# A change to a kernel

A Trainium2 kernel in Tile. Each change is traced through the code before it is run; then its result is given, and at the end why.

## The inputs

From the reference program:

~~~python
D_MODEL = 1024
BATCH = 1
SEQ = 1024
DEPTH = 2
D_MIX = D_MODEL
DN_HEADS = 4
DN_HEAD_DIM = 128
DN_WIDTH = DN_HEADS * DN_HEAD_DIM
DN_CONV = 4
CHUNK = 64
SC_WIDTH = D_MIX - DN_WIDTH
SC_GROUPS = 4
SC_GROUP_DIM = SC_WIDTH // SC_GROUPS
SC_CONV = 3
D_FF = ((8 * D_MODEL + 3 * 256 - 1) // (3 * 256)) * 256
W_IN_COLS = 4 * DN_WIDTH + 2 * DN_HEADS + 3 * SC_WIDTH
EPS = 1e-6
kernel_name = 'hybrid_gdn_shortconv_swiglu'
_drawn_inputs = setup_inputs
def setup_inputs(seed: int = 0) -> dict:
    key = jax.random.key(seed)
    ks = jax.random.split(key, 16)
    f32 = jnp.float32
    def nrm(k, shape, scale):
        return jax.random.normal(k, shape, f32) * scale
    def gain(k, shape):
        return 1.0 + 0.02 * jax.random.normal(k, shape, f32)
    x = nrm(ks[0], (BATCH, SEQ, D_MODEL), 1.0)
    norm1_g = gain(ks[1], (DEPTH, D_MODEL))
    w_in = nrm(ks[2], (DEPTH, D_MODEL, W_IN_COLS), D_MODEL ** -0.5)
    dn_conv_w = nrm(ks[3], (DEPTH, DN_CONV, 3 * DN_WIDTH), DN_CONV ** -0.5)
    dn_a_log = jnp.log(jax.random.uniform(ks[4], (DEPTH, DN_HEADS), f32, 1.0, 16.0))
    dt = jnp.exp(jax.random.uniform(ks[5], (DEPTH, DN_HEADS), f32, math.log(1e-3), math.log(1e-1)))
    dn_dt_bias = dt + jnp.log(-jnp.expm1(-dt))
    dn_norm_g = gain(ks[6], (DEPTH, DN_HEAD_DIM))
    sc_conv_w = nrm(ks[7], (DEPTH, SC_CONV, SC_WIDTH), SC_CONV ** -0.5)
    sc_norm_g = gain(ks[8], (DEPTH, SC_WIDTH))
    w_out = nrm(ks[9], (DEPTH, D_MIX, D_MODEL), D_MIX ** -0.5)
    norm2_g = gain(ks[10], (DEPTH, D_MODEL))
    ffn_w_gate = nrm(ks[11], (DEPTH, D_MODEL, D_FF), D_MODEL ** -0.5)
    ffn_w_up = nrm(ks[12], (DEPTH, D_MODEL, D_FF), D_MODEL ** -0.5)
    ffn_w_down = nrm(ks[13], (DEPTH, D_FF, D_MODEL), D_FF ** -0.5)
    final_norm_g = gain(ks[14], (D_MODEL,))
    return {'x': x, 'norm1_g': norm1_g, 'w_in': w_in, 'dn_conv_w': dn_conv_w,
            'dn_a_log': dn_a_log, 'dn_dt_bias': dn_dt_bias, 'dn_norm_g': dn_norm_g,
            'sc_conv_w': sc_conv_w, 'sc_norm_g': sc_norm_g, 'w_out': w_out,
            'norm2_g': norm2_g, 'ffn_w_gate': ffn_w_gate, 'ffn_w_up': ffn_w_up,
            'ffn_w_down': ffn_w_down, 'final_norm_g': final_norm_g}
def setup_inputs(seed=0):
    import zlib
    import numpy as np
    out = dict(_drawn_inputs(seed))
    spreads = {}
    factors = {'dn_norm_g': 5.197, 'sc_norm_g': 3.296, 'norm2_g': 3.07, 'final_norm_g': 2.871}
    for name, (base, spread) in spreads.items():
        noise = np.random.default_rng([zlib.crc32(name.encode()), seed]).standard_normal(out[name].shape)
        drawn = base * np.exp(spread * noise) if base else spread * noise
        out[name] = __import__('jax').numpy.asarray(drawn.astype(out[name].dtype))
    for name, factor in factors.items():
        out[name] = (out[name] * factor).astype(out[name].dtype)
    return out
~~~

## The kernel

This version passes the check below. Parts that the changes do not touch are left out, as marked.

~~~python
from contextlib import ExitStack
import concourse.bass as bass
import concourse.tile as tile
from concourse import mybir
from concourse.masks import make_identity
from concourse._compat import with_exitstack
F32 = mybir.dt.float32
F32R = mybir.dt.float32r
I32 = mybir.dt.int32
AF = mybir.ActivationFunctionType
ALU = mybir.AluOpType
AX = mybir.AxisListType
PSUM = bass.MemoryType.PSUM
DRAM = bass.MemoryType.DRAM
P = 128
T = 1024
D = 1024
KD = D // P
HALF = 512
NH = 4
NC = T // P
DFF = 2816
# ... lines 23 to 34 stand in the diff
GJ = 3
NG = 3
def dram_ap(t, offset, dims):
    a = t[:]
    return bass.AP(a.tensor, a.offset + offset, dims)
@with_exitstack
def tile_hybrid(ctx, tc, x, norm1_g, w_in, dn_conv_w, dn_a_log, dn_dt_bias, dn_norm_g,
                sc_conv_w, sc_norm_g, w_out, norm2_g, ffn_w_gate, ffn_w_up, ffn_w_down,
                final_norm_g, out):
    nc = tc.nc
    V, S, G, PE = nc.vector, nc.scalar, nc.gpsimd, nc.tensor
    dma = nc.sync.dma_start
    DEPTH = norm1_g.shape[0]
    const = ctx.enter_context(tc.tile_pool(name="const", bufs=1))
    ring = ctx.enter_context(tc.tile_pool(name="ring", bufs=4))
    hpool = ctx.enter_context(tc.tile_pool(name="hpool", bufs=NHB))
    wp = ctx.enter_context(tc.tile_pool(name="wp", bufs=1))
# ... lines 52 to 58 stand in the diff
        if tag == "h":
            return hpool.tile([P, HALF], dt, tag=tag, name=name)
        if tag == "pre":
            t = prep_.tile([P, 16 + HALF], dt, tag=tag, name=name)
            return t[0:shape[0], 0:shape[-1]] if len(shape) == 2 else t[:, 0:HALF].rearrange("p (c i) -> p c i", i=shape[-1])
        return wp.tile(list(shape), dt, tag=tag, bufs=SB[tag], name=name)
    def ps_(tag, name, shape=(P, HALF)):
        return pp.tile(list(shape), F32, tag=tag, bufs=PS[tag], name=name)
    dram = ctx.enter_context(tc.tile_pool(name="dram", bufs=1, space=DRAM))
    ident = const.tile([P, P], F32, name="ident")
    make_identity(nc, ident)
    ones1 = const.tile([P, 1], F32, name="ones1")
    G.memset(ones1, 1.0)
    tri = const.tile([P, P], F32, name="tri")
    G.memset(tri, 1.0)
    G.affine_select(out=tri, in_=tri, compare_op=ALU.is_ge, fill=0.0, base=0,
                    pattern=[[1, P]], channel_multiplier=-1)
# ... lines 76 to 81 left out
    def c_norm1(l, k):
        return cst1[:, l * 8 + k:l * 8 + k + 1]
# ... lines 84 to 95 left out
    xd = dram.tile([P, KD, T], F32, name="xd")
# ... lines 97 to 110 left out
    def rsqrt(xin, shape, name, stream):
# ... lines 112 to 124 left out
        V.scalar_tensor_tensor(y, t, 1.5 * c, y, ALU.add, ALU.mult)
        return y
    def split_w(view, name, kd=KD, w=P, eng=None, tags=None):
        raw = ring.tile([P, kd, w], F32, tag="raw", bufs=3, name=f"raw_{name}")
        dma(raw, view)
        return split_raw(raw, name, eng, tags)
    def split_raw(raw, name, eng=None, tags=None):
        if tags:
            hi, lo = [sb(t, f"{p}_{name}", list(raw.shape), F32R) for t, p in zip(tags, ("hi", "lo"))]
        else:
            hi = ring.tile(list(raw.shape), F32R, tag="whi", bufs=3, name=f"hi_{name}")
            lo = ring.tile(list(raw.shape), F32R, tag="wlo", bufs=3, name=f"lo_{name}")
# ... lines 137 to 147 stand in the diff
        m = sm.tile([P, 4], F32, tag="rr", bufs=2, name=f"rr_{name}")
        V.tensor_scalar(m, ssq, 1.0 / D, EPS, ALU.mult, ALU.add)
        y = sm.tile([P, 4], F32, tag="rowr", bufs=4, name=f"rowr_{name}")
        V.tensor_copy(y, rsqrt(m, [P, 4], name, stream))
        return y
    def make_h(xs, r, gain, bc, name):
        for c in range(4):
            PE.matmul(bc[:, c * P:(c + 1) * P], lhsT=r[:, c:c + 1].broadcast_to([P, P]), rhs=ident,
                      start=True, stop=True)
        res = []
        for k in range(KD):
            hi, lo = hpair(name, k)
            t = sb("z", f"ht_{name}_{k}")
            V.scalar_tensor_tensor(t, xs(k), gain(k), bc, ALU.mult, ALU.mult)
            S.copy(hi, t)
            (G if k % 2 else V).tensor_tensor(lo, t, hi.bitcast(F32), ALU.subtract)
            res.append((hi, lo))
# ... lines 165 to 171 stand in the diff
        key = (l, name)
        if key not in pre_w:
            pre_w[key] = split_w(w_in[l][:, c0:c0 + w].rearrange("(k p) c -> p k c", p=P), name, w=w)
        return pre_w.pop(key)
    def w_in_early(l):
# ... lines 177 to 183 stand in the diff
        def split():
            both = sm.tile([P, KD, 16], F32R, tag="w_ba", bufs=1, name=f"w_ba{l}")
            S.copy(both[:, :, 0:8], raw)
            G.tensor_tensor(both[:, :, 8:16], raw, both[:, :, 0:8].bitcast(F32), ALU.subtract)
            pre_w[l, "ba"] = both
            for t, name, eng in raws:
                pre_w[l, name] = split_raw(t, name, eng)
        return split
    st1 = sb("rr0", "st1", (n_st1, P))
# ... lines 193 to 199 stand in the diff
    dma(st1[0:DEPTH * 8, :], norm1_g.rearrange("l (k p) -> (l k) p", p=P))
    dma(st1[DEPTH * 8:DEPTH * 16, :], norm2_g.rearrange("l (k p) -> (l k) p", p=P))
    dma(st1[DEPTH * 16:, :], dn_conv_w.rearrange("l j (c p) -> (l j c) p", p=P))
    dma(st2[0:DEPTH, :], dn_norm_g)
    dma(st2[DEPTH:DEPTH * 13, :], sc_conv_w.rearrange("l j (c p) -> (l j c) p", p=P))
    dma(st2[DEPTH * 13:DEPTH * 17, :], sc_norm_g.rearrange("l (c p) -> (l c) p", p=P))
    dma(st2[DEPTH * 17:, :], final_norm_g.rearrange("(k p) -> k p", p=P))
    dma(alog, bass.AP(dn_a_log.tensor, dn_a_log.offset, [[0, P], [NH, DEPTH], [1, NH]]))
    dma(dtb, bass.AP(dn_dt_bias.tensor, dn_dt_bias.offset, [[0, P], [NH, DEPTH], [1, NH]]))
    xp = [[None, None] for _ in range(4)]
    for c in range(4):
        for kk in range(2):
            xp[c][kk] = sb(("k", "q")[kk], f"xp_{c}_{kk}")
            dma(xp[c][kk], x[0, HALF + c * P:HALF + (c + 1) * P, kk * HALF:(kk + 1) * HALF])
# ... lines 214 to 227 stand in the diff
    for st, cst, n in ((st1, cst1, n_st1), (st2, cst2, n_st2)):
        ps = ps_("aux", "cps")
        PE.transpose(ps[:, :n], st, ident[:n, :n])
        V.tensor_copy(cst, ps[:, :n])
    split_early()
# ... lines 233 to 254 stand in the diff
    for t in yd + wd:
        dma(full_ap(t), zero)
    for l in range(DEPTH):
        if True:
            w_l = w_in[l]
            hs = [h0, h1]
            sh4 = [P, 4, P]
            def aux(name, shape=(P, HALF)):
                return ps_("aux", name, shape)
            def fx(name, shape=(P, HALF)):
                return ps_("fx", name, shape)
            def bank(tag):
                return lambda name, shape: ps_(tag, name, shape)
            def wcols(c0, n=P):
                return w_l[:, c0:c0 + n].rearrange("(k p) c -> p k c", p=P)
            beta = sm.tile([P, NC, NH], F32, tag="beta", name=f"beta{l}", bufs=1)
            gcum = sm.tile([P, NC, NH], F32, tag="gcum", name=f"gcum{l}", bufs=1)
            neta = sm.tile([P, NC, NH], F32, tag="neta", name=f"neta{l}", bufs=1)
            ngl = sm.tile([P, NC, NH], F32, tag="ngl", name=f"ngl{l}", bufs=1)
            def ba():
# ... lines 275 to 291 left out
                def st(tag):
                    return sm.tile(sh, F32, tag=f"ba_{tag}", bufs=1, name=f"{tag}{nm}")
# ... lines 294 to 298 left out
                y, w, s, s2, p_ = st("y"), st("w"), st("s"), st("e"), st("p")
# ... lines 300 to 307 left out
                for n in (13, 11, 9, 7, 5, 3, 1):
                    V.tensor_tensor(p_, p_, s2, ALU.mult)
                    V.tensor_scalar(p_, p_, 2.0 / n, None, ALU.add)
                V.tensor_tensor(p_, p_, s, ALU.mult)
                V.scalar_tensor_tensor(y, y, 0.0, p_, ALU.max, ALU.add)
                V.scalar_tensor_tensor(y, y, -1.0, alog[:, l:l + 1, :].broadcast_to(sh), ALU.mult, ALU.mult)
                gps = fx(f"gps{nm}")
                PE.matmul(gps[:, :32], lhsT=tri, rhs=y.rearrange("p c h -> p (c h)"), start=True, stop=True)
                V.tensor_copy(gcum, gps[:, :32].rearrange("p (c h) -> p c h", h=NH))
                gtp = fx(f"gtp{nm}", (32, HALF))
                PE.transpose(gtp[:, :P], gcum.rearrange("p c h -> p (c h)"), ident)
                grow = sm.tile([32, P], F32, tag="grow", bufs=1, name=f"grow{nm}")
                V.tensor_copy(grow, gtp[:, :P])
                dma(gd[:], grow)
# ... lines 322 to 330 stand in the diff
                if key not in halos:
                    halos[key] = sm.tile([P, 3], F32, tag=f"halo{key}", bufs=1, name=f"halo{key}_{l}")
                return halos[key]
            def conv_silu(ps, chan, key, half, dst, name):
                halo = halo_of(key)
                pre = sb("pre", f"pre_{name}", (P, 3 + HALF))
                if half == 0:
                    G.memset(pre[:, 0:3], 0.0)
                else:
                    V.tensor_copy(pre[:, 0:3], halo)
                S.copy(pre[:, 3:], ps)
                y = sb("y", f"y_{name}")
                S.activation(y, ps, AF.Copy, scale=c_conv(l, 3, chan))
                if half == 0:
                    V.tensor_copy(halo, pre[:, HALF:HALF + 3])
                for j in range(3):
                    V.scalar_tensor_tensor(y, pre[:, j:j + HALF], c_conv(l, j, chan), y, ALU.mult, ALU.add)
                th = pre[:, 0:HALF]
                S.activation(th, y, AF.Tanh, scale=0.5)
                V.scalar_tensor_tensor(dst, th, 1.0, y, ALU.add, ALU.mult)
            units = {}
            kvq_w = {}
            def kvq(hd, half, ty):
                c0, ch = {"k": (512, 4), "q": (0, 0), "v": (1024, 8)}[ty]
                if (hd, ty) not in kvq_w:
# ... lines 356 to 362 stand in the diff
                sq = sb("sqp", f"sq{nm}", sh4)
                for c in range(4):
                    S.activation(sq[:, c, :], ps[:, c, :], AF.Square, accum_out=dst[:, c:c + 1])
            def transposed(src, nm, bank):
                t = bank(nm, sh4)
                for c in range(4):
                    PE.transpose(t[:, c, :], src[:, c * P:(c + 1) * P], ident)
# ... lines 370 to 398 stand in the diff
                row = sb("row", f"row_{nm}", sh4)
# ... lines 400 to 432 stand in the diff
                ub = sb("ub", f"ub_{l}_{g}", (np_, B, B))
                yb = sb("yb", f"yb_{l}_{g}", (np_, B, B))
                tb = sb("tb", f"tb_{l}_{g}", (np_, B * B // 4))
                for i in range(4):
                    dma(ub[i * 4 * NB:(i + 1) * 4 * NB], diag_ap(ud[i]))
                G.memset(yb, 0.0)
                G.affine_select(out=yb, in_=yb, compare_op=ALU.not_equal, fill=1.0, base=0,
                                pattern=[[1, B], [-1, B]], channel_multiplier=0)
                for j in range(B - 1):
                    r_, n = j + 1, B - 1 - j
                    t = tb[:, :r_ * n].rearrange("p (r n) -> p r n", n=n)
                    V.tensor_tensor(t, yb[:, :r_, j:j + 1].broadcast_to([np_, r_, n]),
# ... lines 445 to 451 left out
            def merge(hd, half, slot):
                nm = f"{l}_{hd}_{half}"
                U = units[hd, half]["U"]
                Y = sb("Y", f"Y_{nm}", sh4)
                X = sb("X", f"X_{nm}", (P, 4, 64))
                dma(X[0:64], dram_ap(wd[slot], 0, [[128, 64], [USZ, 4], [1, 64]]))
                dma(X[64:96, :, 0:32], dram_ap(wd[slot], 64 * 129, [[128, 32], [USZ, 4], [1, 32]]))
                dma(Y, full_ap(yd[slot]))
                rp = aux(f"rp32_{nm}", (P, 4, 32))
                for c in range(4):
                    for o in (0, 64):
                        i0, i1 = slice(o, o + 32), slice(o + 32, o + 64)
                        PE.matmul(rp[i1, c, :], lhsT=U[i0, c, i1], rhs=X[i0, c, 0:32], start=True, stop=True)
# ... lines 465 to 470 stand in the diff
                        i0, i1 = slice(o, o + 32), slice(o + 32, o + 64)
                        PE.matmul(yp[i0, 0, c, :], lhsT=R[i1, c, :], rhs=Y[i1, c, i1], start=True, stop=True)
                    PE.matmul(yp[32:64, 1, c, :], lhsT=Y[32:64, c, 32:64], rhs=R[32:64, c, :],
                              start=True, stop=True)
# ... lines 475 to 485 stand in the diff
                V.tensor_copy(Y[0:64, :, 64:], yp[0:64])
                units[hd, half]["Y"] = Y
            state = {}
# ... lines 489 to 527 stand in the diff
                    sumsq(op[hd], mo[:, i * 4:i * 4 + 4], f"o_{nm}_{i}")
                    V.tensor_tensor(mo[:, i * 4:i * 4 + 4], mo[:, i * 4:i * 4 + 4], units[hd, half]["s2"][:, h4], ALU.mult)
                V.tensor_scalar(mo, mo, 1.0 / P, EPS, ALU.mult, ALU.add)
                ro = rsqrt(mo, [P, 8], f"ro{nm}", "o")
                for i, hd in enumerate(hds):
                    V.scalar_tensor_tensor(mo[:, i * 4:i * 4 + 4], units[hd, half]["s"][:, h4], 0.5, ro[:, i * 4:i * 4 + 4],
                                           ALU.mult, ALU.mult)
                    on = sb("v2", f"on_{nm}_{i}", sh4)
# ... lines 536 to 541 stand in the diff
                th = sb("pre", f"th_{nm}")
                S.activation(th, ps, AF.Tanh, scale=0.5)
# ... lines 544 to 553 stand in the diff
            def sconv(g):
                w = [split_w(wcols(c0 + g * P), f"{t}sc{l}_{g}") for t, c0 in (("c", 2568), ("h", 3080), ("b", 2056))]
                for half in range(2):
                    nm = f"sc{l}_{g}_{half}"
                    pre = sb("pre", f"pre_{nm}", (P, 3 + HALF))
                    halo = halo_of(f"s{g}")
                    if half == 0:
                        G.memset(pre[:, 0:2], 0.0)
                    else:
                        V.tensor_copy(pre[:, 0:2], halo[:, 0:2])
                    m = pre[:, 2:2 + HALF]
                    S.copy(m, proj(w[0], half, f"c{nm}"))
                    V.tensor_tensor(m, proj(w[1], half, f"h{nm}"), m, ALU.mult)
                    if half == 0:
                        V.tensor_copy(halo[:, 0:2], pre[:, HALF:HALF + 2])
                    y = sb("y", f"y_{nm}")
                    S.activation(y, m, AF.Copy, scale=c_sconv(l, 2, g))
                    for j in range(2):
# ... lines 572 to 578 stand in the diff
                V.tensor_scalar(m, m, 1.0 / P, EPS, ALU.mult, ALU.add)
                r = rsqrt(m, [P, 32], f"r_{nm}", "s")
                rp = fx(f"rt_{nm}", (32, HALF))
                PE.transpose(rp[:, :P], r, ident)
# ... lines 583 to 632 stand in the diff
                if d == 0:
                    S.activation(acc[0], src, AF.Square)
                    return
                sq = sb("z", f"sq_{name}")
                S.activation(sq, src, AF.Square)
                if d + 1 < KD:
                    V.tensor_tensor(acc[0], acc[0], sq, ALU.add)
                else:
                    acc.append(sq)
            def psx(name, shape=(P, HALF)):
                return ps_("fx", name, shape)
# ... lines 644 to 649 left out
            def split(src, tags, name, eng=V):
                res = []
                for tag, p in zip(tags, ("hi", "lo")):
                    nm = f"{p}_{name}"
                    res.append(hpool.tile([P, HALF], F32R, tag="h", name=nm) if tag == "h"
# ... lines 655 to 658 left out
            B = {q: [] for q in QORD}
            cnt = [0, 0, 0]
            class Weights:
# ... lines 662 to 666 left out
                def load(self, i):
                    self.m.append(ring.tile([P, 2 * self.nj, P], F32, tag="raw", bufs=3, name=f"m{i}_{self.name}"))
                    dma(self.m[i], self.view(i))
                def split(self, src, n, qs):
                    hi = ring.tile([P, n * self.nj, P], F32R, tag="whi", bufs=3, name=f"hi{qs[0]}_{self.name}")
                    lo = ring.tile([P, n * self.nj, P], F32R, tag="wlo", bufs=3, name=f"lo{qs[0]}_{self.name}")
# ... lines 673 to 680 left out
                def parts(self):
                    self.load(1)
                    m = self.m
                    s = sb(("yb", "ub")[cnt[0] % 2], f"s_{self.name}", (P, 2 * self.nj, P))
# ... lines 685 to 687 left out
                    s1, s2 = [s.rearrange("p (j s) c -> p s j c", s=2)[:, i] for i in range(2)]
# ... lines 689 to 730 left out
                            V.tensor_tensor(self.u2, ps["P7"], self.u2, ALU.add)
# ... lines 732 to 748 left out
            for half in range(2):
                nm = f"{l}_{half}"
                for i, k in enumerate(korder):
                    oh, ol = hpair(f"o{nm}", i)
                    ot = sb("q", f"ot_{nm}_{k}")
                    dma(ot, od[k][half][:])
                    if k >= 4:
                        rb = sb("kdec", f"rb_{nm}_{k}")
# ... lines 757 to 774 left out
                acc = [sb("pre", f"acc2_{nm}")]
# ... lines 776 to 815 left out
                        t2 = sb(("pre", "y")[j % 2], f"t2_{l}_{j}")
# ... lines 817 to 835 left out
                    G.tensor_tensor(st["P7"], b22, b12, ALU.subtract)
                    G.tensor_tensor(st["P4"], b21, st["P6"], ALU.subtract)
# ... lines 838 to 872 left out
            xT = [[None] * KD, [None] * KD]
# ... lines 874 to 916 left out
            def end(half, acc):
                nonlocal h0, h1
                r = stats(acc[half], f"n1_{l + 1}_{half}")
                if not last_layer:
# ... lines 921 to 928 left out
                    else:
                        h1 = h
                    return
                for c in range(4):
                    ts_ = slice(half * HALF + c * P, half * HALF + (c + 1) * P)
                    tl = slice(c * P, (c + 1) * P)
                    xt = ring.tile([P, D], F32, tag="raw", bufs=3, name=f"xo_{half}_{c}")
# ... lines 936 to 953 left out
            acc = [[sb("pre", f"acc1_{l}_{h}")] for h in range(2)]
# ... lines 955 to 970 left out
def kernel(**inputs):
# ... lines 972 to 977 left out
    arrays, args = {}, []
    for name in _INS:
        a = _np.ascontiguousarray(inputs[name])
        arrays[f"in_{name}_dram"] = a
        args.append(nc.dram_tensor(f"in_{name}_dram", a.shape, _mybir.dt.from_np(a.dtype), kind="ExternalInput").ap())
    for i, (shape, dtype) in enumerate(_OUTS):
        dt = _mybir.dt.from_np(_np.dtype(dtype))
        args.append(nc.dram_tensor(f"out_{i}_dram", shape, dt, kind="ExternalOutput").ap())
# ... lines 986 to 990 left out
~~~

## The check

Each version is built for the chip and then run in the instruction-level simulator with its race detector on. The run must end, and the outputs must be finite and agree with the reference within bounds. A version can fail by a data race, a semaphore race, a deadlock, NaN or inf, wrong values, a read of memory that it has not written, or a refusal by the build. The simulator fills memory that was never written with NaN and refuses most reads of bytes that still belong to an earlier tile. Tile gives a tile its slot at its first write; tiles of one tag take their slots in the order in which the code first writes them, while other ready work may be reordered; a deadlock over slots is found when the kernel is built. The race detector takes semaphore waits and drains, with what follows from them, as order. Queue order serves between TensorE's matmuls and transposes, except in the row-tile case below; on another engine it does not order a compute instruction's write after an earlier compute instruction's read, whatever the distance. It also counts as data races, when nothing orders them, two engines on one PSUM bank and 32-partition quadrant, reads included; two matmuls from different row tiles of one tiling mode into one bank and quadrant; and two Pool instructions in which different Q7 cores both read or both write the same 16 partitions, the cores being counted from each operand's start partition. A wait on an engine's compute instruction covers its earlier compute instructions. Most reads of SBUF or PSUM bytes last written under another tensor's name are refused, padding included.

## Change 1, to the kernel above

~~~diff
--- before.py
+++ after.py
@@ -23,12 +23,13 @@
 NF = DFF // P
 EPS = 1e-6
 BASE = 32
+LAG, TOK_LAG, SC_LAG, INV_LAG, GATE_LAG = 6, 36, 30, 110, 10
 NHB = 32
 QORD = ("P1", "P6", "P5", "P2", "P7", "P3", "P4")
 ADDS = {"P1": (0,), "P6": (), "P5": (1, 3), "P2": (0,), "P7": (2, 3), "P3": (1,), "P4": (2,)}
 BANKS = ("ch0", "ch1", "o0", "o1", "mm", "mm", "aux", "fx")
 BT = {"P1": [("h", "h")] * 4, "P2": [("h", "h")] * 4, "P6": [("h", "h")] * 4, "P5": [("h", "h")] * 4,
-      "P7": [("k", "q")] * 4, "P3": [("kdec", "v2")] * 4, "P4": [("U", "Y"), ("U", "Y"), ("row", "A"), ("v", "A")]}
+      "P7": [("k", "q")] * 4, "P3": [("kdec", "v2")] * 4, "P4": [("U", "Y"), ("U", "Y"), ("row", "A"), ("row", "A")]}
 BT2 = {"P1": [("h", "h")] * 3, "P5": [("h", "h")] * 3, "P2": [("h", "h")] * 3, "P6": [("h", "h")] * 3,
        "P7": [("k", "q")] * 3, "P3": [("kdec", "v2")] * 3, "P4": [("k", "q"), ("kdec", "v2"), ("h", "h")]}
 STG = ("pre", "h", "pre", "h", "pre", "h")
@@ -52,7 +53,7 @@
     prep_ = ctx.enter_context(tc.tile_pool(name="prep", bufs=3))
     sm = ctx.enter_context(tc.tile_pool(name="sm", bufs=2))
     pp = ctx.enter_context(tc.tile_pool(name="pp", bufs=1, space=PSUM))
-    SB = {"y": 2, "z": 4, "k": 4, "v": 1, "q": 4, "row": 1, "eta": 1, "sqp": 1, "kdec": 4, "v2": 4, "U": 4, "A": 4,
+    SB = {"y": 2, "z": 4, "k": 4, "q": 4, "row": 2, "eta": 1, "sqp": 1, "kdec": 4, "v2": 4, "U": 4, "A": 4,
           "Y": 4, "ub": 1, "yb": 1, "tb": 1, "X": 1, "R": 2, "rr0": 1, "rr1": 1, "vn0": 1, "vn1": 1, "St": 6}
     PS = {"mm": 2, "fx": 1, "aux": 1, "ch0": 1, "ch1": 1, "o0": 1, "o1": 1}
     def sb(tag, name, shape=(P, HALF), dt=F32):
@@ -137,11 +138,13 @@
         S.copy(hi, raw)
         (eng or V).tensor_tensor(lo, raw, hi.bitcast(F32), ALU.subtract)
         return hi, lo
-    def mm3(ps, w, m, n):
+    last_mm = [None]
+    def mm3(ps, w, m, n, tick=None):
         for k in range(n):
-            PE.matmul(ps, lhsT=w(k)[0], rhs=m(k)[0], start=k == 0, stop=False)
-            PE.matmul(ps, lhsT=w(k)[0], rhs=m(k)[1], start=False, stop=False)
-            PE.matmul(ps, lhsT=w(k)[1], rhs=m(k)[0], start=False, stop=k == n - 1)
+            for i, j in ((0, 0), (0, 1), (1, 0)):
+                last_mm[0] = PE.matmul(ps, lhsT=w(k)[i], rhs=m(k)[j], start=k + i + j == 0, stop=k + i == n).ins
+                if tick:
+                    tick()
     def hpair(name, k):
         return [hpool.tile([P, HALF], F32R, tag="h", name=f"h{p}_{name}_{k}") for p in ("hi", "lo")]
     def row_r(ssq, name, stream="n"):
@@ -165,7 +168,7 @@
         return res
     def wsl(w):
         return lambda k: (w[0][:, k, :], w[1][:, k, :])
-    XT0 = ["U"] * 4 + ["row", "eta", "v", "sqp"]
+    XT0 = ["U"] * 4 + ["row", "eta", "row", "sqp"]
     XT1 = ["Y"] * 4 + ["A"] * 4
     pre_w = {}
     def w_in_tile(l, c0, name, w=P):
@@ -177,7 +180,7 @@
         raw = sm.tile([P, KD, 8], F32, tag="ba_raw", bufs=1, name=f"raw_ba{l}")
         dma(raw, w_in[l][:, 2048:2056].rearrange("(k p) c -> p k c", p=P))
         raws = []
-        for c0, name, eng in ((512, f"k{l}_0", G), (0, f"q{l}_0", G)):
+        for c0, name, eng in ((512, f"k{l}_0", G), (0, f"q{l}_0", G), (1024, f"v{l}_0", G)):
             t = ring.tile([P, KD, P], F32, tag="raw", bufs=3, name=f"raw_{name}")
             dma(t, w_in[l][:, c0:c0 + P].rearrange("(k p) c -> p k c", p=P))
             raws.append((t, name, eng))
@@ -193,7 +196,8 @@
     st2 = sb("rr1", "st2", (n_st2, P))
     xts = []
     for c in range(4):
-        xt = ring.tile([P, D], F32, tag="raw", bufs=3, name=f"xt_{c}") if c < 3 else sb("ub", f"xt_{c}", (P, D))
+        xt = sb(("ub", "yb")[c], f"xt_{c}", (P, D)) if c < 2 else \
+            ring.tile([P, D], F32, tag=("whi", "wlo")[c - 2], bufs=3, name=f"xt_{c}")
         dma(xt, x[0, c * P:(c + 1) * P, :])
         xts.append(xt)
     split_early = w_in_early(0)
@@ -214,14 +218,17 @@
     XTB = ("ch0", "ch1", "o0", "o1")
     xT = [[sb(XT0[k], f"xT0_{k}") for k in range(KD)], [sb(XT1[k], f"xT1_{k}") for k in range(KD)]]
     ss = sm.tile([P, 4], F32, tag="ss0", name="ss0")
+    s2x = sm.tile([P, 4, 2], F32, tag="ss1", bufs=1, name="ss1_0")
     for c, xt in enumerate(xts):
-        sq = sb("yb", f"sq0_{c}", (P, D))
-        S.activation(sq, xt, AF.Square, accum_out=ss[:, c:c + 1])
+        for kk in range(2):
+            sq = sb("z", f"sq0_{c}_{kk}")
+            S.activation(sq, xt[:, kk * HALF:(kk + 1) * HALF], AF.Square, accum_out=s2x[:, c, kk:kk + 1])
         for kk in range(2):
             ps = ps_(XTB[(c * 2 + kk) % 4], f"xtp_{c}_{kk}", (P, 4, P))
             for k in range(4):
                 PE.transpose(ps[:, k, :], xt[:, (kk * 4 + k) * P:(kk * 4 + k + 1) * P], ident)
             if c == 3 and kk == 0:
+                V.tensor_tensor(ss, s2x[:, :, 0], s2x[:, :, 1], ALU.add)
                 r = row_r(ss, "n1_0_0")
             for k in range(4):
                 V.tensor_copy(xT[0][kk * 4 + k][:, c * P:(c + 1) * P], ps[:, k, :])
@@ -233,22 +240,25 @@
     h0 = make_h(lambda k: xT[0][k], r, lambda k: c_norm1(0, k), ps_("fx", "bc_n1_0_0"), "n1_0_0")
     for k in range(KD):
         dma(xd[:, k, 0:HALF], xT[0][k])
-    s2x = sm.tile([P, 4, 2], F32, tag="ss1", bufs=1, name="ss1_1")
-    for c in range(4):
-        for kk in range(2):
-            sq = sb("z", f"sq1_{c}_{kk}")
-            S.activation(sq, xp[c][kk], AF.Square, accum_out=s2x[:, c, kk:kk + 1])
-            ps = ps_(XTB[(c * 2 + kk) % 4], f"xtp1_{c}_{kk}", (P, 4, P))
-            for k in range(4):
-                PE.transpose(ps[:, k, :], xp[c][kk][:, k * P:(k + 1) * P], ident)
-            for k in range(4):
-                S.copy(xT[1][kk * 4 + k][:, c * P:(c + 1) * P], ps[:, k, :])
-    ss = sm.tile([P, 4], F32, tag="ss0", name="ss0_1")
-    V.tensor_tensor(ss, s2x[:, :, 0], s2x[:, :, 1], ALU.add)
-    r = row_r(ss, "n1_0_1")
-    h1 = make_h(lambda k: xT[1][k], r, lambda k: c_norm1(0, k), ps_("fx", "bc_n1_0_1"), "n1_0_1")
-    for k in range(KD):
-        dma(xd[:, k, HALF:], xT[1][k])
+    def x_half1():
+        s2x = sm.tile([P, 4, 2], F32, tag="ss1", bufs=1, name="ss1_1")
+        for c in range(4):
+            for kk in range(2):
+                sq = sb("z", f"sq1_{c}_{kk}")
+                S.activation(sq, xp[c][kk], AF.Square, accum_out=s2x[:, c, kk:kk + 1])
+                ps = ps_(XTB[(c * 2 + kk) % 4], f"xtp1_{c}_{kk}", (P, 4, P))
+                for k in range(4):
+                    PE.transpose(ps[:, k, :], xp[c][kk][:, k * P:(k + 1) * P], ident)
+                for k in range(4):
+                    S.copy(xT[1][kk * 4 + k][:, c * P:(c + 1) * P], ps[:, k, :])
+        ss = sm.tile([P, 4], F32, tag="ss0", name="ss0_1")
+        V.tensor_tensor(ss, s2x[:, :, 0], s2x[:, :, 1], ALU.add)
+        r = row_r(ss, "n1_0_1")
+        h = make_h(lambda k: xT[1][k], r, lambda k: c_norm1(0, k), ps_("fx", "bc_n1_0_1"), "n1_0_1")
+        for k in range(KD):
+            dma(xd[:, k, HALF:], xT[1][k])
+        return h
+    h1 = None
     S.activation(alog, alog, AF.Exp)
     zero = sb("kdec", "zero", (P, 4, P))
     G.memset(zero, 0.0)
@@ -322,9 +332,26 @@
                 V.tensor_scalar(ngl, gcum, -1.0, None, ALU.mult)
                 S.activation(neta, gcum, AF.Exp)
                 V.tensor_scalar(neta, neta, -1.0, None, ALU.mult)
+            jobs = []
+            def spawn(gen, lag=0):
+                jobs.append([lag, gen])
+            def move(job):
+                with tc.issue_after(last_mm[0]):
+                    try:
+                        job[0] = next(job[1])
+                    except StopIteration:
+                        jobs.remove(job)
+            def tick():
+                for job in list(jobs):
+                    job[0] -= 1
+                    if job[0] <= 0:
+                        move(job)
+            def drain():
+                while jobs:
+                    move(min(jobs, key=lambda j: j[0]))
             def proj(w, half, name):
                 ps = ps_("mm", f"ps_{name}")
-                mm3(ps, wsl(w), lambda k: hs[half][k], KD)
+                mm3(ps, wsl(w), lambda k: hs[half][k], KD, tick)
                 return ps
             halos = {}
             def halo_of(key):
@@ -356,7 +383,7 @@
                     kvq_w[hd, ty] = w_in_tile(l, c0 + hd * P, f"{ty}{l}_{hd}")
                 nm = f"{ty}{l}_{hd}_{half}"
                 ps = proj(kvq_w[hd, ty], half, nm)
-                dst = sb(ty, f"{ty}T_{nm}")
+                dst = sb({"v": "z"}.get(ty, ty), f"{ty}T_{nm}")
                 conv_silu(ps, ch + hd, f"c{ty}{hd}", half, dst, nm)
                 units.setdefault((hd, half), {})[ty] = dst
             def sumsq(ps, dst, nm):
@@ -370,29 +397,38 @@
                 return t
             def s8(tag, nm, bufs=2, n=8):
                 return sm.tile([P, n], F32, tag=f"d_{tag}", bufs=bufs, name=f"{tag}_{nm}")
+            def key_tok(hd, half):
+                nm = f"{l}_{hd}_{half}"
+                u, ss = units[hd, half], stat(hd)["ss"]
+                ktok = transposed(u["k"], f"ktok_{nm}", aux)
+                u["kdec"] = sb("kdec", f"kdec_{nm}", sh4)
+                S.copy(u["kdec"], ktok)
+                sumsq(ktok, ss[:, half * 4:half * 4 + 4], f"k_{nm}")
+            def query_tok(hd, half):
+                nm = f"{l}_{hd}_{half}"
+                qtok = transposed(units[hd, half]["q"], f"qtok_{nm}", fx)
+                sumsq(qtok, stat(hd)["ss"][:, 8 + half * 4:12 + half * 4], f"q_{nm}")
+            stats_of = {}
+            def stat(hd):
+                if hd not in stats_of:
+                    nm = f"{l}_{hd}"
+                    stats_of[hd] = {"ss": s8("ss", nm, 2, 16), "gl": s8("gl", nm, 3)}
+                return stats_of[hd]
             def head_stats(hd):
-                nm = f"{l}_{hd}"
-                ss = s8("ss", nm, 2, 16)
-                for half in range(2):
-                    u = units[hd, half]
-                    ktok = transposed(u["k"], f"ktok_{nm}_{half}", aux)
-                    u["kdec"] = sb("kdec", f"kdec_{nm}_{half}", sh4)
-                    S.copy(u["kdec"], ktok)
-                    sumsq(ktok, ss[:, half * 4:half * 4 + 4], f"k_{nm}_{half}")
-                    qtok = transposed(u["q"], f"qtok_{nm}_{half}", bank("ch0"))
-                    sumsq(qtok, ss[:, 8 + half * 4:12 + half * 4], f"q_{nm}_{half}")
+                nm, d = f"{l}_{hd}", stat(hd)
+                ss = d["ss"]
                 V.tensor_scalar(ss, ss, 4 * EPS, None, ALU.add)
                 r = rsqrt(ss, [P, 16], f"r_{nm}", "kq")
                 irk, c2, s_, s2_ = s8("irk", nm), s8("c2", nm), s8("s", nm, 3), s8("s2", nm, 3)
-                V.tensor_tensor(irk, ss[:, 0:8], r[:, 0:8], ALU.mult)
                 V.tensor_tensor(c2, beta[:, :, hd], r[:, 0:8], ALU.mult)
                 V.tensor_tensor(c2, c2, r[:, 0:8], ALU.mult)
+                V.tensor_tensor(irk, ss[:, 0:8], r[:, 0:8], ALU.mult)
                 V.tensor_scalar(s_, r[:, 8:16], 128.0 ** -0.5, None, ALU.mult)
                 V.tensor_tensor(s2_, s_, s_, ALU.mult)
-                gl = s8("gl", nm, 3)
+                d.update(irk=irk, c2=c2, s=s_, s2=s2_)
                 for half in range(2):
-                    units[hd, half].update(irk=irk, c2=c2, s=s_, s2=s2_, gl=gl)
-            def prep(hd, half, slot):
+                    units[hd, half].update(d)
+            def decay(hd, half):
                 nm = f"{l}_{hd}_{half}"
                 u = units[hd, half]
                 h4 = slice(half * 4, half * 4 + 4)
@@ -400,33 +436,43 @@
                 dma(row, dram_ap(gd, (half * 16 + hd) * P, [[0, P], [NH * P, 4], [1, P]]))
                 eta = sb("eta", f"eta_{nm}", sh4)
                 S.activation(eta, row, AF.Exp)
-                V.tensor_copy(u["gl"][:, h4], eta[:, :, P - 1])
-                kd = s8("kd", nm, 2, 4)
+                V.tensor_copy(stat(hd)["gl"][:, h4], eta[:, :, P - 1])
+                kd = s8("kd", nm, 4, 4)
                 V.tensor_tensor(kd, row[:, :, P - 1], gcum[:, h4, hd], ALU.subtract)
                 S.activation(kd, kd, AF.Exp)
-                c2 = u["c2"][:, h4]
-                V.tensor_tensor(kd, kd, c2, ALU.mult)
                 G.affine_select(out=row, in_=row, compare_op=ALU.is_ge, fill=-1e30, base=0,
                                 pattern=[[0, 4], [1, P]], channel_multiplier=-1)
                 for c in range(4):
                     S.activation(row[:, c, :], row[:, c, :], AF.Exp, bias=ngl[:, half * 4 + c, hd:hd + 1])
-                G.tensor_tensor(row, row, c2.unsqueeze(2).broadcast_to(sh4), ALU.mult)
-                V.tensor_tensor(u["kdec"], u["kdec"], kd.unsqueeze(2).broadcast_to(sh4), ALU.mult)
-                vtok = transposed(u["v"], f"vtok_{nm}", bank("ch1"))
-                v2 = sb("v2", f"v2_{nm}", sh4)
-                V.scalar_tensor_tensor(v2, vtok, 0.5, u["irk"][:, h4].unsqueeze(2).broadcast_to(sh4),
-                                       ALU.mult, ALU.mult)
+                u.update(row=row, eta=eta, kd=kd)
+            def gram(hd, half, slot):
+                nm = f"{l}_{hd}_{half}"
+                u = units[hd, half]
+                h4 = slice(half * 4, half * 4 + 4)
+                row, c2 = u["row"], u["c2"][:, h4]
+                V.tensor_tensor(row, row, c2.unsqueeze(2).broadcast_to(sh4), ALU.mult)
                 U = sb("U", f"U_{nm}", sh4)
                 A = sb("A", f"A_{nm}", sh4)
                 for src, dst in (("k", U), ("q", A)):
-                    gp = ps_({"k": "o0", "q": "o1"}[src], f"g{src}_{nm}", sh4)
+                    gp = ps_({"k": "aux", "q": "fx"}[src], f"g{src}_{nm}", sh4)
                     for c in range(4):
                         cs = slice(c * P, (c + 1) * P)
                         PE.matmul(gp[:, c, :], lhsT=u["k"][:, cs], rhs=u[src][:, cs], start=True, stop=True)
                     V.tensor_tensor(dst, gp, row, ALU.mult)
-                G.tensor_tensor(u["q"], u["q"], eta.rearrange("p c i -> p (c i)"), ALU.mult)
                 dma(full_ap(ud[slot]), U)
-                u.update(U=U, A=A, v2=v2)
+                G.tensor_tensor(u["q"], u["q"], u["eta"].rearrange("p c i -> p (c i)"), ALU.mult)
+                V.tensor_tensor(u["kd"], u["kd"], c2, ALU.mult)
+                V.tensor_tensor(u["kdec"], u["kdec"], u["kd"].unsqueeze(2).broadcast_to(sh4), ALU.mult)
+                u.update(U=U, A=A)
+            def value_tok(hd, half):
+                nm = f"{l}_{hd}_{half}"
+                u = units[hd, half]
+                h4 = slice(half * 4, half * 4 + 4)
+                vtok = transposed(u["v"], f"vtok_{nm}", aux)
+                v2 = sb("v2", f"v2_{nm}", sh4)
+                V.scalar_tensor_tensor(v2, vtok, 0.5, u["irk"][:, h4].unsqueeze(2).broadcast_to(sh4),
+                                       ALU.mult, ALU.mult)
+                u["v2"] = v2
             def invert(g):
                 B = BASE
                 np_ = 4 * 4 * NB
@@ -465,6 +511,7 @@
                 R = sb("R", f"R32_{nm}", (P, 4, 32))
                 for o in (32, 96):
                     S.activation(R[o:o + 32], rp[o:o + 32], AF.Copy, scale=-1.0)
+                yield LAG
                 yp = aux(f"yp32_{nm}", (P, 2, 4, 32))
                 for c in range(4):
                     for o in (0, 64):
@@ -475,11 +522,13 @@
                 V.tensor_copy(X[32:64, :, 0:32], yp[32:64, 1, :, :])
                 for o in (0, 64):
                     V.tensor_copy(Y[o:o + 32, :, o + 32:o + 64], yp[o:o + 32, 0, :, :])
+                yield LAG
                 rp = aux(f"rp64_{nm}", (P, 4, 64))
                 for c in range(4):
                     PE.matmul(rp[64:, c, :], lhsT=U[0:64, c, 64:], rhs=X[0:64, c, :], start=True, stop=True)
                 R = sb("R", f"R64_{nm}", (P, 4, 64))
                 S.activation(R[64:], rp[64:], AF.Copy, scale=-1.0)
+                yield LAG
                 yp = aux(f"yp64_{nm}", (P, 4, 64))
                 for c in range(4):
                     PE.matmul(yp[0:64, c, :], lhsT=R[64:, c, :], rhs=Y[64:, c, 64:], start=True, stop=True)
@@ -489,39 +538,47 @@
             def chain(g, half):
                 hds = (2 * g, 2 * g + 1)
                 op = {hd: ps_(f"o{hd % 2}", f"op_{l}_{hd}_{half}", sh4) for hd in hds}
+                def chp(hd, n, c):
+                    return ps_(f"ch{hd % 2}", f"{n}_{l}_{hd}_{half}_{c}", (P, P))
                 for c in range(4):
                     first = half == 0 and c == 0
                     last = half == 1 and c == 3
                     cs = slice(c * P, (c + 1) * P)
+                    rr, vn = {}, {}
                     for hd in hds:
-                        u, nm, St = units[hd, half], f"{l}_{hd}_{half}_{c}", state.get(hd)
-                        def chp(n):
-                            return ps_(f"ch{hd % 2}", f"{n}_{nm}", (P, P))
+                        u = units[hd, half]
                         if first:
-                            rr = u["v2"][:, c, :]
-                        else:
-                            cp = chp("kS")
-                            PE.matmul(cp, lhsT=u["k"][:, cs], rhs=St, start=True, stop=True)
-                            rr = sb(f"rr{hd % 2}", f"rr_{nm}", (P, P))
-                            V.scalar_tensor_tensor(rr, cp, neta[:, half * 4 + c, hd:hd + 1], u["v2"][:, c, :],
-                                                   ALU.mult, ALU.add)
-                        cp = chp("TR")
-                        PE.matmul(cp, lhsT=u["Y"][:, c, :], rhs=rr, start=True, stop=True)
-                        vn = sb(f"vn{hd % 2}", f"vn_{nm}", (P, P))
-                        S.copy(vn, cp)
+                            rr[hd] = u["v2"][:, c, :]
+                            continue
+                        cp = chp(hd, "kS", c)
+                        PE.matmul(cp, lhsT=u["k"][:, cs], rhs=state[hd], start=True, stop=True)
+                        rr[hd] = sb(f"rr{hd % 2}", f"rr_{l}_{hd}_{half}_{c}", (P, P))
+                        V.scalar_tensor_tensor(rr[hd], cp, neta[:, half * 4 + c, hd:hd + 1], u["v2"][:, c, :],
+                                               ALU.mult, ALU.add)
+                        PE.matmul(op[hd][:, c, :], lhsT=u["q"][:, cs], rhs=state[hd], start=True, stop=False)
+                    if not first:
+                        yield LAG
+                    for hd in hds:
+                        cp = chp(hd, "TR", c)
+                        PE.matmul(cp, lhsT=units[hd, half]["Y"][:, c, :], rhs=rr[hd], start=True, stop=True)
+                        vn[hd] = sb(f"vn{hd % 2}", f"vn_{l}_{hd}_{half}_{c}", (P, P))
+                        S.copy(vn[hd], cp)
+                    yield LAG
+                    for hd in hds:
+                        u = units[hd, half]
                         if not last:
-                            cp = chp("SU")
-                            PE.matmul(cp, lhsT=u["kdec"][:, c, :], rhs=vn, start=True, stop=True)
-                            Sn = sb("St", f"S_{nm}", (P, P))
+                            cp = chp(hd, "SU", c)
+                            PE.matmul(cp, lhsT=u["kdec"][:, c, :], rhs=vn[hd], start=True, stop=True)
+                            Sn = sb("St", f"S_{l}_{hd}_{half}_{c}", (P, P))
                             if first:
                                 V.tensor_copy(Sn, cp)
                             else:
-                                V.scalar_tensor_tensor(Sn, St, u["gl"][:, half * 4 + c:half * 4 + c + 1], cp,
+                                V.scalar_tensor_tensor(Sn, state[hd], u["gl"][:, half * 4 + c:half * 4 + c + 1], cp,
                                                        ALU.mult, ALU.add)
                             state[hd] = Sn
-                        if not first:
-                            PE.matmul(op[hd][:, c, :], lhsT=u["q"][:, cs], rhs=St, start=True, stop=False)
-                        PE.matmul(op[hd][:, c, :], lhsT=u["A"][:, c, :], rhs=vn, start=first, stop=True)
+                        PE.matmul(op[hd][:, c, :], lhsT=u["A"][:, c, :], rhs=vn[hd], start=first, stop=True)
+                    if not last:
+                        yield LAG
                 nm, h4 = f"{l}_{g}_{half}", slice(half * 4, half * 4 + 4)
                 mo = s8("mo", nm)
                 for i, hd in enumerate(hds):
@@ -536,6 +593,9 @@
                     for c in range(4):
                         S.activation(on[:, c, :], op[hd][:, c, :], AF.Copy, scale=mo[:, i * 4 + c:i * 4 + c + 1])
                     units[hd, half]["on"] = on
+                yield GATE_LAG
+                for hd in hds:
+                    gate(hd, half)
             def zproj(hd, half, w):
                 nm = f"z{l}_{hd}_{half}"
                 ps = proj(w, half, nm)
@@ -544,10 +604,14 @@
                 z = sb("z", f"z_{nm}")
                 V.scalar_tensor_tensor(z, th, 1.0, ps, ALU.add, ALU.mult)
                 units[hd, half]["z"] = z
+                gate(hd, half)
             def gate(hd, half):
                 u = units[hd, half]
+                if "on" not in u or "z" not in u or "gated" in u:
+                    return
+                u["gated"] = True
                 z = u["z"]
-                ot = transposed(u["on"].rearrange("p c i -> p (c i)"), f"ot_{l}_{hd}_{half}", bank(f"ch{hd % 2}"))
+                ot = transposed(u["on"].rearrange("p c i -> p (c i)"), f"ot_{l}_{hd}_{half}", aux)
                 V.tensor_tensor(z, ot.rearrange("p c i -> p (c i)"), z, ALU.mult)
                 dma(od[hd][half][:], z)
             sc_m = sm.tile([P, 4, NC], F32, tag="s_m", bufs=1, name=f"m_sc{l}")
@@ -572,7 +636,10 @@
                         V.scalar_tensor_tensor(y, pre[:, j:j + HALF], c_sconv(l, j, g), y, ALU.mult, ALU.add)
                     V.tensor_tensor(y, proj(w[2], half, f"b{nm}"), y, ALU.mult)
                     dma(od[4 + g][half][:], y)
-                    sumsq(transposed(y, f"sp_{nm}", fx), sc_m[:, g, half * 4:half * 4 + 4], f"_{nm}")
+                    def stats_job(y=y, half=half, nm=nm):
+                        sumsq(transposed(y, f"sp_{nm}", fx), sc_m[:, g, half * 4:half * 4 + 4], f"_{nm}")
+                        yield from ()
+                    spawn(stats_job(), SC_LAG)
             def sc_norm():
                 nm = f"sc{l}"
                 m = sc_m.rearrange("p g c -> p (g c)")
@@ -583,50 +650,61 @@
                 rrow = sm.tile([32, P], F32, tag="grow", bufs=1, name=f"rrow_{nm}")
                 V.tensor_copy(rrow, rp[:, :P])
                 dma(rd[:], rrow)
-            for g in range(2):
-                slots = {}
-                for hd in (2 * g, 2 * g + 1):
-                    if hd == 0:
-                        for ty in "kqv":
-                            kvq(hd, 0, ty)
+            def call(fn, *args):
+                fn(*args)
+                yield from ()
+            def head(hd, group):
+                order = [(ty, half) for half in range(2) for ty in "kqv"] if hd == 0 else \
+                    [(ty, half) for ty in "kqv" for half in range(2)]
+                for ty, half in order:
+                    if hd == 0 and (ty, half) == ("k", 1):
+                        if l == 0:
+                            hs[1] = x_half1()
                         ba()
-                        for ty in "kq":
-                            kvq(hd, 1, ty)
-                    else:
-                        for ty in "kq":
-                            for half in range(2):
-                                kvq(hd, half, ty)
+                    if ty == "v":
+                        decay(hd, half)
+                    kvq(hd, half, ty)
+                    if ty == "k":
+                        spawn(call(key_tok, hd, half), TOK_LAG)
+                    elif ty == "q":
+                        spawn(call(query_tok, hd, half), TOK_LAG)
+                def finish():
                     head_stats(hd)
+                    yield 12
                     for half in range(2):
-                        if (hd, half) != (0, 0):
-                            kvq(hd, half, "v")
-                        slots[hd, half] = len(slots)
-                        prep(hd, half, slots[hd, half])
+                        gram(hd, half, (hd % 2) * 2 + half)
+                        value_tok(hd, half)
+                        yield 24
+                    if group is not None:
+                        spawn(group, 0)
+                spawn(finish(), TOK_LAG)
+            def group(g):
+                yield 12
                 invert(g)
+                yield INV_LAG
                 for half in range(2):
                     for hd in (2 * g, 2 * g + 1):
-                        merge(hd, half, slots[hd, half])
+                        yield from merge(hd, half, (hd % 2) * 2 + half)
+                    yield LAG
+                    yield from chain(g, half)
+            head(0, None)
+            head(1, group(0))
+            for hd in range(2):
+                w = split_w(wcols(1536 + hd * P), f"z{l}_{hd}")
                 for half in range(2):
-                    chain(g, half)
-                if g == 0:
-                    for hd in range(2):
-                        w = split_w(wcols(1536 + hd * P), f"z{l}_{hd}")
-                        for half in range(2):
-                            zproj(hd, half, w)
-                    for half in range(2):
-                        for hd in range(2):
-                            gate(hd, half)
-                    sconv(0)
+                    zproj(hd, half, w)
+            sconv(0)
+            head(2, None)
+            head(3, group(1))
             for g in range(1, 4):
                 sconv(g)
-            sc_norm()
             w = [split_w(wcols(1536 + hd * P), f"z{l}_{hd}") for hd in (2, 3)]
             for half in range(2):
                 for i in range(2):
                     zproj(2 + i, half, w[i])
-            for half in range(2):
-                for i in range(2):
-                    gate(2 + i, half)
+                    if half + i == 0:
+                        sc_norm()
+            drain()
         if True:
             last_layer = l + 1 == DEPTH
             def accum_sq(acc, src, d, name):
~~~

### Trace

1. The diff, hunk by hunk:
 - Lag constants are added. `BT["P4"]` and `XT0` lose tag `v`; `SB` drops `v` and raises `row` to 2.
 - `mm3` becomes a loop with `start=k + i + j == 0`, `stop=k + i == n`, records `last_mm` and calls `tick`.
 - `w_in_early` gains a third raw tile for `v{l}_0`.
 - The `xt` tiles move to `ub`, `yb`, `whi`, `wlo`; the squares go to `z` in halves, through `s2x`.
 - The second half of x moves into `x_half1`, with `h1 = None` at first.
 - `spawn`, `move`, `tick`, `drain` are added; `proj` ticks.
 - `v` is written under tag `z`.
 - `head_stats` and `prep` are divided into `key_tok`, `query_tok`, `stat`, `decay`, `gram`, `value_tok`, in banks `aux` and `fx`.
 - `merge` and `chain` become generators; `gate` runs when both `on` and `z` exist, in `aux`.
 - `sconv` statistics become a job, and the driver becomes `head`, `group` and `drain`.

2. `mm3` flags. With n = 8, start holds only at k=0, i=0, j=0. At k=0 the pair (0,1) gives 1 and (1,0) gives 1, so no second start. Stop holds at k + i = 8, which is only k=7, i=1, the last of 24 matmuls. A middle trip, k=4, gives sums 4 and 5, neither flag. The accumulation is the same as before: one start clears the bank's bits and the other 23 add, as the Trainium skill's page on PSUM describes for a group. Closed.

3. Input tiles. `xt_0` goes to `ub`, `xt_1` to `yb`, `xt_2` to `whi`, `xt_3` to `wlo`, each [P, 1024] F32, 4096 bytes. A `whi` weight is [P, 8, 128] F32R, also 4096 bytes. Does the early split of three weights find slots? `whi` has 3: `xt_2`, hi_k, hi_q, then hi_v needs `xt_2` back. Its readers are the squares and transposes, all traced before `split_early()`, so the slot returns. The raw tag holds exactly three early weights. Closed.

4. The row sum. `s2x` gets c=0..3 and kk=0..1 through `accum_out`. At c=3, kk=0 the line `V.tensor_tensor(ss, s2x[:, :, 0], s2x[:, :, 1], ALU.add)` is traced after both squares of c=3, because the square loop stands in front of the transpose loop. All eight columns have writers. Closed.

5. `hs[1]`. At l=0, `hs = [h0, h1]` has None second. Who reads it first? `kvq(0, 1, "k")` and `ba()`; both come after `hs[1] = x_half1()`, which stands under `(ty, half) == ("k", 1)`. For l=1, `end` sets `h1`. `x_half1` uses banks ch0, ch1, o0, o1 before any chain of layer 0. Closed.

6. Tick and jobs. `move` uses `last_mm[0]`, first set by the first `proj` before any job runs. `tick` iterates a copy of `jobs`, and a job that ends is removed. A job body runs no `proj`, so ticks do not recurse. `drain` moves the smallest lag until empty. Closed.

7. The order within head 0, run by hand. `order` for hd == 0 is `[(ty, half) for half in range(2) for ty in "kqv"]`, that is (k,0), (q,0), (v,0), (k,1), (q,1), (v,1).
 - Trip 1: kvq(0,0,"k"); key_tok spawned at lag 36.
 - Trip 2: kvq(0,0,"q") brings the tick count to 48; query_tok spawned.
 - Trip 3: (v,0). The test for ("k", 1) is false. `if ty == "v": decay(hd, half)` calls `decay(0, 0)`.
 - Trip 4: (k,1). Here `x_half1()` and then `ba()` run.
 So `decay(0, 0)` is traced one trip before `ba()`.

8. What does `decay(0, 0)` read? `dma(row, dram_ap(gd, (half * 16 + hd) * P, ...))` reads the DRAM tile `gd` at offset 0. `V.tensor_tensor(kd, row[:, :, P - 1], gcum[:, h4, hd], ALU.subtract)` reads `gcum` chunks 0..3, head 0. `bias=ngl[:, half * 4 + c, hd:hd + 1]` reads `ngl`.
 Who writes them? The printed body of `ba` has `V.tensor_copy(gcum, gps[...])`, `dma(gd[:], grow)` and `V.tensor_scalar(ngl, gcum, -1.0, ...)`. `beta`, `gcum`, `neta`, `ngl` are new tiles per layer, declared beside `def ba()`.

9. Could something earlier fill them? The only other calls before trip 3 are kvq for k and q, and by tick 72 at most `key_tok(0, 0)` has run, due at tick 60; it reads `u["k"]` and writes the stat tile. `ba` is no job; its one call is in trip 4. Could Tile reorder the read behind the write? Dependencies follow the code's order: the read comes first, so `ba`'s write is a write after that read, and nothing makes the read wait for it. The old driver called `ba()` after the three half-0 projections and ran `prep`, which held these reads, only after `head_stats`; that order is what the change loses. At l=0 the `gd` bytes and the `gcum` and `ngl` tiles have had no writer at all. The suspicion stands.

10. At l=1, `gd` would hold layer 0's sums and `gcum` again a tile without a write; the failure at l=0 comes first. The other decays, (0,1) onward, follow `ba()` and are sound in this respect.

11. Slots. `eta` has one slot, and `decay(0, 1)` needs it back from `gram(0, 0)`, traced later. Does gram depend on that second write? `gram(0, 0)` wants `head_stats(0)`, which wants key and query sums of both halves, none of them from `decay(0, 1)`. Other ready work may go ahead, so no cycle is shown. `z` with 4 slots takes v of heads 0 and 1, each released by `value_tok`; no cycle is shown there either. `kd` has 4 slots of 32 bytes per partition, a small growth.

12. Operands. `gram` multiplies `row` on V from SBUF; `gp` in `aux` or `fx` is read by V; GpSimd touches only `q`, `eta`, and `row` in `affine_select`, all SBUF. Legal as to memory.

13. Weighing: the read in `decay(0, 0)` of `gd`, `gcum` and `ngl` ahead of `ba()` is met on every schedule, in layer 0. It is expected to surface as a read of memory never written. A refusal in the build, because the tile has no slot when read, or NaN downstream, are lesser possibilities.

Verdict before the run: it reads memory that it has not written, or goes out of bounds (chance of passing: 4 in 100).

### Result

The version deadlocked.

~~~text
DeadlockException: Deadlock detected!
Tile yb_0_1_3349 (needed by I-3355, InstMemset from kernel.py::484) is waiting for a slot of tag 'yb' of pool 'wp' (bufs=1); all of that tag's slots are held by yb_0_0_1653.
Tile pre_k0_0_1_904 (needed by I-905, InstTensorCopy from kernel.py::367) is waiting for a slot of tag 'pre' of pool 'prep' (bufs=3); all of that tag's slots are held by pre_k0_0_0_486, pre_q0_0_0_524, pre_v0_0_0_591.
Tile kT_k0_0_0_484 (needed by I-496, InstTensorScalarPtr from kernel.py::377) is waiting for a slot of tag 'k' of pool 'wp' (bufs=4); all of that tag's slots are held by xp_0_0_221, xp_1_0_225, xp_2_0_229, xp_3_0_233.
Tile qT_q0_0_0_522 (needed by I-534, InstTensorScalarPtr from kernel.py::377) is waiting for a slot of tag 'q' of pool 'wp' (bufs=4); all of that tag's slots are held by xp_0_1_223, xp_1_1_227, xp_2_1_231, xp_3_1_235.
Tile y_v0_0_0_594 (needed by I-595, InstActivation from kernel.py::370) is waiting for a slot of tag 'y' of pool 'wp' (bufs=2); all of that tag's slots are held by y_k0_0_0_489, y_q0_0_0_527.
Tile raw_z0_0_1414 (needed by I-1415, InstDMACopy from kernel.py::130) is waiting for a slot of tag 'raw' of pool 'ring' (bufs=3); all of that tag's slots are held by raw_k0_1_1013, raw_q0_1_1152, raw_v0_1_1299.
Tile hi_k0_1_1015 (needed by I-1017, InstTensorCopy from kernel.py::138) is waiting for a slot of tag 'whi' of pool 'ring' (bufs=3); all of that tag's slots are held by hi_k0_0_370, hi_q0_0_374, hi_v0_0_378.
Tile w_ba1_10548 (needed by I-10549, InstTensorCopy from kernel.py::189) is waiting for a slot of tag 'w_ba' of pool 'sm' (bufs=1); all of that tag's slots are held by w_ba0_367.
If the tiles on a line above must be live at the same time, raise bufs= for their tag or give some of them another tag.
  line 1064, in kernel: with _tile.TileContext(nc) as tc:
~~~

## Trying a fix

The message shows `kT_k0_0_0` waiting for the four `k` slots of `xp_0_0` to `xp_3_0`, and `y_v0_0_0` for `y_k0_0_0` and `y_q0_0_0`. The `xp` tiles go free only after the squares in `x_half1`, whose `sq1` tiles have tag `z`. Since the change, `vT` also has tag `z` and is written in trip 3, before `x_half1` in trip 4. So `sq1` stands behind `vT`, which needs `y_v0_0_0`, which needs `y_k0_0_0`, which is held until `kT` is written, which needs `xp`: a cycle. The line at fault is the test for `("k", 1)`. It also causes steps 7 to 9's unwritten reads in `decay(0, 0)`. A repair must trace `x_half1()` and `ba()` before both `vT` and `decay(0, 0)`; testing for `("v", 0)` does, and keeps two projections ahead.

~~~diff
--- before.py
+++ after.py
@@ -658,5 +658,5 @@
                     [(ty, half) for ty in "kqv" for half in range(2)]
                 for ty, half in order:
-                    if hd == 0 and (ty, half) == ("k", 1):
+                    if hd == 0 and (ty, half) == ("v", 0):
                         if l == 0:
                             hs[1] = x_half1()
~~~

The `sq1` tiles and the second half's `ht` tiles now take `z` before `vT`, need neither `kT` nor `y`, and release all eight `xp` tiles. `decay(0, 0)` follows the writers of `gd`, `gcum` and `ngl`. No job is due by tick 48, so `fx` and `aux` are free of jobs there, and no space is added. The risk lies in omitted lines of `ba` and in later slot cycles, over `z`, `v2` or `raw`, that this one hid. Chance of passing: 82 in 100.

The patched version read memory that it had not written, or went out of bounds.

~~~text
RuntimeError: Attempt to read data for sbuf tensor m_sc0_458 (id: 98) accessed memory that's partially uninitialized
~~~

### A second try, on top of the first

The first fault is gone: the build finds no deadlock and no read of `gd` or `gcum` is reported. Another one shows that it hid: `m_sc0_458`, the tile `sc_m`, is read partly unwritten. Its columns are filled by `stats_job` through `sumsq`, spawned with `SC_LAG` 30 after the last projection of each half of `sconv`. `sc_norm()` reads all 32 columns at `half + i == 0`, after one `zproj`, which gives 8 times 3, or 24 ticks. The job of `sconv(3)`, half 1, still has 6 to go, so its four columns have no writer. The change's `if half + i == 0:` is at fault. With the job left to `tick` at a lag of 30, a repair needs at least 30 ticks before `sc_norm()`; after the second `zproj` there are 48. Moving the call keeps the lag. `head_stats` has no such gap: its token jobs are spawned earlier with the same lag.

~~~diff
--- before.py
+++ after.py
@@ -703,5 +703,5 @@
                 for i in range(2):
                     zproj(2 + i, half, w[i])
-                    if half + i == 0:
+                    if half == 0 and i == 1:
                         sc_norm()
             drain()
~~~

The last `stats_job` runs on tick 30, inside the second `zproj`, so `sc_norm()` at tick 48 finds all 32 columns written, once per layer. It still precedes `drain()` and the readers of `rd`, and adds no tile. The call only moves one projection later, so a new slot cycle through `fx` or `grow` is unlikely. What remains is a fault in later parts, not printed, that the simulator had not reached. Chance of passing: 86 in 100.

The patched version passed the check.

The run confirms the two edits together (the patched version was not run on a chip). The first was also run alone: it got through the build and stopped at the read of `sc_m`. The second was not tested alone. They cure the slot ring, the early `decay(0, 0)` and the early `sc_norm()`. "A repair must trace `x_half1()` and `ba()` before both" is too strong: `sq1` squares on a tag whose earlier tiles do not wait for `kT` would also break the ring, and `decay(0, 0)` need only come after `ba()`. One projection fewer precedes the second half of x. Another place for the second edit is `SC_LAG`, at 24 or less.

## Why change 1 failed

Two rules decide. By Tile's rule, tiles of one tag are first written in code order, so a tile can wait behind an earlier one of its tag even when a slot is free. The kernel before the change transposed the second half of x before any `kvq`, and gave v its own tag.

A delayed job counts as a writer only from the tick that runs it. Before the change, `sumsq` stood inside `sconv`, so `sc_norm()` always came after it.

On a chip. The build stops while the instructions are being ordered, so no program exists and nothing reaches a chip.

The trace in hindsight. Step 11 went wrong: "`z` with 4 slots takes v of heads 0 and 1 ... no cycle is shown there either." It counted slots and never set the first writes of `z` in order. Step 5 checked only the banks of `x_half1`, not that `xp` still fills `k` and `q`. The line `xp[c][kk] = sb(("k", "q")[kk], ...)` beside `"z": 4, "k": 4, "q": 4` was the place to start.

Step 13 therefore ranked wrongly. The `decay(0, 0)` fault of steps 7 to 9 is in the code, but the build stopped first, so its effect was never run. The patched version calls `ba()` before it.

Step 6 closed the jobs without setting their lags against their readers, and no step visited `sc_norm()`. Its read of `sc_m` is what the first try's run reported, once the build went through.

To carry over. When a change delays the code that frees borrowed tiles, or moves a tile to another tag, list the first writes of each tag in code order and follow what each must wait for; a tag with free slots can still close a cycle through its order. When it turns a write into a delayed job, count the ticks up to each reader.
